# A change to a kernel

A Trainium2 kernel in raw Bass. Each change is traced through the code before it is run; then its result is given, and at the end why.

## The inputs

From the reference program:

~~~python
D_MODEL = 1024
BATCH = 1
SEQ = 256
DEPTH = 1
DEC_BATCH = 8
DEC_SEQ = 8
PAST_LEN = 2048
PAGE_SIZE = 128
H_A = 4
DK_A = 128
DV_A = 128
W_A = H_A * DV_A
CONV_W = 4
CONV_DIM = 2 * H_A * DK_A + W_A
GDN_CHUNK = 64
H_B = 4
DK_B = 64
DV_B = 128
W_B = H_B * DV_B
GK_RANK = 16
GLA_GATE_NORM = 16.0
GLA_CHUNK = 16
N_EXPERTS = 32
TOP_K = 4
D_FF = 1024
SWIGLU_LIMIT = 7.0
SWIGLU_ALPHA = 1.702
MOE_BLOCK = 128
RMS_EPS = 1e-6
IN_SIZES = (CONV_DIM, W_A, H_A, H_A, H_B * DK_B, H_B * DK_B, W_B, W_B, GK_RANK, D_MODEL, D_MODEL)
IN_DIM = sum(IN_SIZES)
kernel_name = "hybrid_gdn_gla_moe_step"
_drawn_inputs = setup_inputs
def setup_inputs(seed: int = 0) -> dict:
    key = jax.random.key(seed)
    ks = jax.random.split(key, 32)
    f32 = jnp.float32
    def nrm(k, shape, scale):
        return jax.random.normal(k, shape, f32) * scale
    L = DEPTH
    dt = jnp.exp(jax.random.uniform(ks[9], (L, H_A), f32, math.log(1e-3), math.log(1e-1)))
    return {
        "x_prompt": nrm(ks[0], (BATCH, SEQ, D_MODEL), 1.0),
        "x_sample": nrm(ks[1], (DEC_BATCH, DEC_SEQ, D_MODEL), 1.0),
        "state_gdn": nrm(ks[2], (L, DEC_BATCH, H_A, DK_A, DV_A), 0.5),
        "state_gdn_conv": nrm(ks[3], (L, DEC_BATCH, CONV_W - 1, CONV_DIM), 1.0),
        "state_gla": nrm(ks[4], (L, DEC_BATCH, H_B, DK_B, DV_B), 0.5),
        "norm1_w": 1.0 + nrm(ks[5], (L, D_MODEL), 0.02),
        "w_in": nrm(ks[6], (L, D_MODEL, IN_DIM), D_MODEL ** -0.5),
        "conv_w": nrm(ks[7], (L, CONV_W, CONV_DIM), CONV_W ** -0.5),
        "a_log": jnp.log(jax.random.uniform(ks[8], (L, H_A), f32, 1.0, 16.0)),
        "dt_bias": dt + jnp.log(-jnp.expm1(-dt)),
        "gdn_norm_w": 1.0 + nrm(ks[10], (L, DV_A), 0.02),
        "gla_gk_up": nrm(ks[11], (L, GK_RANK, H_B * DK_B), GK_RANK ** -0.5),
        "gla_gk_b": nrm(ks[12], (L, H_B * DK_B), 0.01),
        "gla_norm_w": 1.0 + nrm(ks[13], (L, DV_B), 0.02),
        "w_up_a": nrm(ks[14], (L, W_A, D_MODEL), W_A ** -0.5),
        "w_up_b": nrm(ks[15], (L, W_B, D_MODEL), W_B ** -0.5),
        "w_o": nrm(ks[16], (L, D_MODEL, D_MODEL), D_MODEL ** -0.5),
        "norm2_w": 1.0 + nrm(ks[17], (L, D_MODEL), 0.02),
        "w_router": nrm(ks[18], (L, D_MODEL, N_EXPERTS), D_MODEL ** -0.5),
        "b_router": nrm(ks[19], (L, N_EXPERTS), 0.01),
        "w_gate_up": nrm(ks[20], (L, N_EXPERTS, D_MODEL, 2 * D_FF), D_MODEL ** -0.5),
        "b_gate_up": nrm(ks[21], (L, N_EXPERTS, 2 * D_FF), 0.01),
        "w_down": nrm(ks[22], (L, N_EXPERTS, D_FF, D_MODEL), D_FF ** -0.5),
        "b_down": nrm(ks[23], (L, N_EXPERTS, D_MODEL), 0.01),
        "norm_f_w": 1.0 + nrm(ks[24], (D_MODEL,), 0.02),
    }
def setup_inputs(seed=0):
    import zlib
    import numpy as np
    out = dict(_drawn_inputs(seed))
    spreads = {}
    factors = {'gla_gk_b': 8.0, 'b_gate_up': 8.0, 'b_down': 8.0, 'norm_f_w': 2.849}
    for name, (base, spread) in spreads.items():
        noise = np.random.default_rng([zlib.crc32(name.encode()), seed]).standard_normal(out[name].shape)
        drawn = base * np.exp(spread * noise) if base else spread * noise
        out[name] = jnp.asarray(drawn.astype(out[name].dtype))
    for name, factor in factors.items():
        out[name] = (out[name] * factor).astype(out[name].dtype)
    return out
~~~

## The kernel

This version passes the check below. Parts that the changes do not touch are left out, as marked.

~~~python
from contextlib import ExitStack
import concourse.bass as bass
from concourse import mybir
F32 = mybir.dt.float32
U32 = mybir.dt.uint32
I32 = mybir.dt.int32
ALU = mybir.AluOpType
ACT = mybir.ActivationFunctionType
AX_X = mybir.AxisListType.X
D = 1024
KD = D // 128
HEADS = 4
DK_A, DV = 128, 128
DK_B = 64
QKV = 3 * HEADS * 128
QT = QKV // 128
PROMPT, BATCHES, STEPS = 256, 8, 8
TOK = PROMPT + BATCHES * STEPS
# ... lines 19 to 27 left out
SLOTS = 64
# ... lines 29 to 38 left out
GU, CHUNKS = 4, 6
# ... lines 40 to 91 left out
def build(nc, x_prompt, x_sample, state_gdn, state_gdn_conv, state_gla, norm1_w, w_in, conv_w, a_log, dt_bias,
# ... lines 93 to 95 left out
    with ExitStack() as ctx:
        def sb(name, shape, dt=F32):
            return ctx.enter_context(nc.sbuf_tensor(name, shape, dt))
        def sem(name):
            return ctx.enter_context(nc.semaphore(name))
        def flat(t, a, shape):
            n = 1
            for k in shape:
                n *= k
            v = t[:, a:a + n]
            if len(shape) == 1:
                return v
            names = "abcd"[:len(shape)]
            return v.rearrange("p (" + " ".join(names) + ") -> p " + " ".join(names),
                               **dict(zip(names[1:], shape[1:])))
# ... lines 111 to 120 left out
        cat = flat(ring, W1, (QT, CATN))
# ... lines 122 to 145 left out
        xbuf = sb("xbuf", [128, 3 * D])
        x_tm = flat(xbuf, 0, (3, D))
# ... lines 148 to 156 left out
        h2b = sb("h2b", [128, QT * TOK])
        qkv = flat(h2b, 0, (QT, TOK))
        merged = flat(h2b, 0, (2, KD, 128))
        merged_s = flat(h2b, 2 * D, (KD, 64))
        gate_b23 = flat(h2b, KD * TOK, (2, TOK))
        lgp = flat(h2b, QT * TOK - 128, (128,))
# ... lines 163 to 177 left out
        tails = flat(ring, W0 + 768, (QT, 27))
# ... lines 179 to 215 left out
        ident = sb("ident", [128, 128])
        ones = sb("ones", [128, 128])
# ... lines 218 to 231 left out
        bank = [ctx.enter_context(nc.psum_tensor(f"bank{i}", [128, 512], F32)) for i in range(8)]
        xTe = flat(zgb, 0, (KD, 2 * SLOTS))
        pre = flat(zgb, 1024, (2, 512))
        y_sl = flat(hTb, 0, (D,))
        Psel = flat(oABb, 2 * D, (3, 2 * SLOTS))
        Gsel = flat(qkgb, 3 * 512, (3, 2 * SLOTS))
        GTs = flat(hTb, 1024, (TOK,))
        hm = [flat(zgb, 2048, (4, 2, SLOTS)), flat(oABb, 0, (4, 2, SLOTS))]
# ... lines 240 to 244 left out
        h2 = flat(h2b, 0, (2, D))
        h2s = flat(h2b, 2 * D, (512,))
        xs = flat(xbuf, 2 * D, (512,))
        bdn = zgb[0:EXPERTS, D:2 * D]
        b_raw = flat(h2b, 3200, (512,))
        bcol = flat(masks, 0, (4, 128))
        n2b, nfb = oABb[:, 0:D], oABb[:, D:2 * D]
        n2s, nfs = flat(vflat, 1024, (512,)), flat(xbuf, 2 * D + 512, (512,))
# ... lines 253 to 258 stand in the diff
        wfull = [sem(f"wfull{i}") for i in range(MIX + WO)]
# ... lines 260 to 267 stand in the diff
        s_x = [sem(f"x_in{i}") for i in range(3)]
        s_rows, s_small, s_misc, s_state = (sem(n) for n in (
            "rows_in", "small_in", "misc_in", "state_in"))
        s_cst, xl_ready, xg2_ready = sem("cst_in"), sem("xl_ready"), sem("xg2_ready")
        first_ready, moe_zero, s_n2p = sem("first_ready"), sem("moe_zero"), sem("n2p_in")
        wr_ready = sem("wr_ready")
        s_x2, s_bias, s_late = sem("x_again"), sem("expert_bias_in"), sem("late_in")
# ... lines 275 to 305 left out
        def mid(ap2, n):
            return ap2.unsqueeze(1).to_broadcast([ap2.shape[0], n, ap2.shape[1]])
        def last(ap2, n):
            return ap2.unsqueeze(2).to_broadcast([ap2.shape[0], ap2.shape[1], n])
        def full(eng, name):
            b, u = PSUM_USE[name]
            eng.wait_ge(pfull[b], u + 1)
            return bank[b]
# ... lines 314 to 345 left out
        def expert_chunk(e, c):
            w, r, i = (w_gate_up, 256 * c, 2) if c < GU else (w_down, 512 * (c - GU), 4)
# ... lines 348 to 360 left out
        def _(sp):
            for s in range(2):
                sp.dma_start(x_tm[:, s, :], x_prompt[0, 128 * s:128 * s + 128, :]).then_inc(s_x[s], 16)
            sp.dma_start(x_tm[0:64, 2, :], x_sample.rearrange("b t d -> (b t) d")).then_inc(s_x[2], 16)
# ... lines 365 to 371 left out
            for i in range(MIX):
                n = panels[i].shape[1]
                sp.dma_start(slot(i).rearrange("p (k n) -> p k n", k=n), panels[i]).then_inc(wfull[i], 16)
                if i == 0:
# ... lines 376 to 378 left out
                    sp.dma_start(hb[:, 0:4], dt_bias.to_broadcast([128, 4])).then_inc(s_misc, 16)
                    sp.dma_start(hb[:, 4:8], a_log.to_broadcast([128, 4])).then_inc(s_misc, 16)
# ... lines 381 to 384 left out
            sp.dma_start(brt[:, :], b_router.to_broadcast([128, EXPERTS])).then_inc(s_misc, 16)
# ... lines 386 to 406 left out
            for j in (2, 3):
                sp.dma_start(aside_5[j - 1], end_piece(GU + 1)[:, D * j:D * j + D]).then_inc(aside_5_full, 16)
            sp.dma_start(aside_4_half, end_piece(GU)[:, D * 2 + 512:D * 3]).then_inc(aside_half_full, 16)
# ... lines 410 to 413 left out
            sp.dma_start(aside_5[0], end_piece(GU + 1)[:, D:2 * D]).then_inc(aside_5_full, 16)
# ... lines 415 to 419 left out
            for g in range(PIECES + 1, 4 * CHUNKS):
                sp.wait_ge(e_free[g % PIECES], g // PIECES)
                load(g, 0)
            def load_quad(i, final=False):
                first = (i % QUADS) * 4
                for g in range(4 * CHUNKS):
                    p = g % PIECES
                    sp.wait_ge(e_free[p], i * USES + g // PIECES)
                    if final and g == 4 * CHUNKS - 1:
# ... lines 429 to 432 left out
                    elif final and g in (2 * CHUNKS - 2, 2 * CHUNKS - 1):
                        c = g - 2 * CHUNKS + CHUNKS
                        n = 2 * D + 512 if c == GU else D
# ... lines 436 to 444 left out
            sp.dma_start(y_prompt[0, 0:128, :], x_tm[:, 0, :]).then_inc(y_out, 16)
# ... lines 446 to 449 left out
            for f in range(2):
                sp.wait_ge(fin_dve, 3 + f)
                c = slice(512 * f, 512 * f + 512)
                sp.dma_start(y_prompt[0, 128:256, c], x_tm[:, 1, c]).then_inc(y_out, 16)
# ... lines 454 to 456 left out
        def _(pool):
# ... lines 458 to 462 left out
            step(pool.memset(ident[:, :], 0.0))
            select(ident[:, :], ident[:, :], [[-1, 128]], 0, 1, ALU.not_equal, 1.0)
            step(pool.memset(ones[:, :], 1.0), consts)
            select(triu[:, :], ones[:, :], [[1, 128]], 0, -1)
            for i, b in enumerate(LEVELS[1:]):
                v = blk[:, i, :].rearrange("p (n b) -> p n b", b=b)
                o = ones[:, :].rearrange("p (n b) -> p n b", b=b)
# ... lines 470 to 473 left out
            for i in range(7):
                big = blk[:, i, :] if i < 6 else ones[:, :]
                small = blk[:, i - 1, :] if i > 0 else ident[:, :]
# ... lines 477 to 479 left out
            select(pairs[:, :], ident[:, :], [[-1, 128]], 64, 1, ALU.not_equal, 1.0)
# ... lines 481 to 491 left out
            step(pool.tensor_tensor(sel4[:, :], ident[:, 0:24], ident[:, 32:56], ALU.add))
            for g in range(2, 4):
                step(pool.tensor_tensor(sel4[:, :], sel4[:, :], ident[:, 32 * g:32 * g + 24], ALU.add))
            step(pool.tensor_tensor(sel32[:, :], ident[:, 0:32], ident[:, 32:64], ALU.add))
            for g in range(2, 4):
                step(pool.tensor_tensor(sel32[:, :], sel32[:, :], ident[:, 32 * g:32 * g + 32], ALU.add))
# ... lines 498 to 517 left out
            pool.dma_start(x_tm[:, 0:2, :], x_prompt[0].rearrange("(s p) d -> p s d", p=128)).then_inc(s_x2, 16)
# ... lines 519 to 529 left out
            pool.dma_start(n2b, norm2_w.to_broadcast([128, D])).then_inc(s_late, 16)
            for f in range(2):
                r, c = slice(64 * f, 64 * f + 64), slice(512 * f, 512 * f + 512)
                pool.dma_start(n2s[r, :], norm2_w[:, c].to_broadcast([64, 512])).then_inc(s_late, 16)
            full(pool, "lg1")
            step(pool.memset(y_sl, 0.0), moe_zero)
            step(pool.memset(GTs, 0.0), moe_zero)
            pool.wait_ge(h2_ready, 1)
# ... lines 538 to 548 stand in the diff
            seen = []
            def take(name):
                assert psum_order()[len(seen)] == name, (name, psum_order()[len(seen)])
                seen.append(name)
                b, u = PSUM_USE[name]
                if u:
                    pe.wait_ge(pfree[b], u)
                return bank[b]
# ... lines 557 to 568 left out
            def busy(n):
                for _ in range(n):
                    pe.matmul(bank[7][:, 0:128], ones[:, :], ones[:, :], start=True, stop=True)
            pe.wait_ge(consts, 2)
            busy(10)
            for s in range(3):
                if s == 1:
                    pe.wait_ge(s_rows, 16 * 6)
                    o = take("cols")
                    done(pe.transpose(o[:, 0:68], rows[0:68, :], ident[0:68, 0:68]), "cols")
                n = TILE_N[s]
                pe.wait_ge(xs_ready, s + 1)
                for f in range(2):
                    o = take(f"xT{s}{f}")
                    for k in range(4):
                        mm = pe.matmul(o[:, 128 * k:128 * k + n], x_tm[0:n, s, 512 * f + 128 * k:512 * f + 128 * k + 128],
# ... lines 585 to 590 left out
            for t in range(QT):
                panel_in(t // 2)
                done(fm(f"qkv{t}", t // 2, 128 * (t % 2), hT), f"qkv{t}")
                if t == 0:
                    pe.wait_ge(s_cst, 16)
                    o = take("cst")
                    for j in range(QT):
                        mm = pe.transpose(o[:, 24 * j:24 * j + 24], cst_rows[:, 128 * j:128 * j + 128], ident[0:24, 0:24])
# ... lines 599 to 606 left out
            def square_sums(i, src, ready, first):
                o = take(f"nrm{i}")
                for h in range(HEADS):
                    pe.wait_ge(ready, first + h + 1)
                    mm = pe.matmul(o[32 * h:32 * h + 32, 0:TOK], ones[:, 0:32], src[:, h, :], start=True, stop=True)
                done(mm, f"nrm{i}")
            def spread_roots(i, src, ready):
                pe.wait_ge(ready, i + 1)
                for h in range(HEADS):
                    o = take(f"nb{4 * i + h}")
                    done(pe.matmul(o[:, 0:TOK], ones[32 * h:32 * h + 1, :], src[32 * h:32 * h + 1, :], start=True, stop=True),
# ... lines 618 to 621 left out
            def halves(o, lhs, w, start, stop, width=512):
                for f in range(2):
                    mm = pe.matmul(o[64 * f:64 * f + 64, 0:width], lhs, w[f] if isinstance(w, list) else
                                   w[:, width * f:width * f + width], start=start, stop=stop)
                return mm
            def vb(s):
# ... lines 628 to 631 left out
                for k in range(KD if s == 2 else 0):
                    mm = halves(o, hT[:, k, PROMPT:TOK], [panel(P_VB + f, KD)[:, k, :] for f in range(2)], k == 0,
# ... lines 634 to 639 left out
            for i, src in enumerate((oA, oB)):
# ... lines 641 to 680 left out
            for s in range(3):
# ... lines 682 to 684 left out
                lhs = ones[0:n, 0:n] if s < 2 else b8[0:n, 0:n]
# ... lines 686 to 694 left out
            for s in range(3):
                n, a = TILE_N[s], TILE_0[s]
                mm = pe.matmul(o[32:32 + HEADS, a:a + n], beta[0:n, s, :], ident[0:n, 0:n], start=True, stop=True)
# ... lines 698 to 1001 left out
            def place_before(s, o):
                n = TILE_N[s]
                for r in range(0, 128, n):
                    for i, q in enumerate(TILE_ORDER[:TILE_ORDER.index(s)]):
                        pe.matmul(o[r:r + n, 0:EXPERTS], ones[0:TILE_N[q], 0:n], msk[0:TILE_N[q], q, :], start=(i == 0),
# ... lines 1007 to 1013 left out
            def count(s, o):
                return pe.matmul(o[:, 0:EXPERTS], ones[0:TILE_N[s], :], msk[0:TILE_N[s], s, :], start=(s == TILE_ORDER[0]),
                                 stop=(s == TILE_ORDER[-1]))
            def first_tokens(s, f):
                o = p3(bank[FIRST[f]], 4, 2 * SLOTS)
                pe.wait_ge(first_ready, TILE_ORDER.index(s) + 1)
                for k in range(4):
                    c = 256 * (k // 2) + k % 2
                    mm = pe.matmul(o[:, k, :], x_tm[:, s, 512 * f + c:512 * f + c + 255:2], Psel[:, s, :], start=False,
                                   stop=(s == TILE_ORDER[-1]), skip_group_check=True)
                return mm
            def sample_tokens(rows_of, banks):
                for k in range(4):
                    c = 256 * (k // 2) + k % 2
                    for f in range(2):
                        u = slice(64 * f, 64 * f + 64)
                        pe.matmul(p3(bank[banks[f]], 4, 2 * SLOTS)[:, k, :], rows_of[u, c:c + 255:2], Psel[u, 2, :],
                                  start=(k == 0), stop=False, skip_group_check=True)
            def next_tokens(s, f):
                o = p3(bank[7 - f], 4, 2 * SLOTS)
# ... lines 1034 to 1039 left out
            for k in range(KD):
                if k == KD - 1:
                    pe.wait_ge(mrg_ready, KD)
                mm = halves(o, merged_s[:, k, :], wo_slot(k // 2)[:, D * (k % 2):D * (k % 2) + D], k == 0, k == KD - 1)
# ... lines 1044 to 1052 left out
            for j in range(4):
                mm = pe.transpose(o[:, 128 * j:128 * j + 128], b_raw[:, j:512:4], ident[:, :])
# ... lines 1055 to 1096 left out
            def first_weights():
                pe.wait_ge(gate_ready, 3)
                o = take("wT")
                for s in range(3):
                    n, a = TILE_N[s], TILE_0[s]
                    mm = pe.transpose(o[0:EXPERTS, a:a + n], gate_all[0:n, s, 0:EXPERTS], ident[0:n, 0:n])
# ... lines 1103 to 1106 left out
            def turn_gates():
                for s in range(3):
                    n, a = TILE_N[s], TILE_0[s]
                    mm = pe.transpose(bank[0][:, a:a + n], Gsel[0:n, s, :], ident[0:n, 0:n])
                mm.then_inc(gt_full, 1)
            def scatter(j, b, start=True):
                if j < 4:
                    s, f = j // 2, j % 2
                    mm = pe.matmul(bank[b][:, :], GTs[:, TILE_0[s]:TILE_0[s] + 128], y_sl[:, 512 * f:512 * f + 512],
                                   start=start, stop=True)
                else:
                    mm = halves(bank[b], GTs[:, PROMPT:TOK], y_sl, True, True)
                mm.then_inc(sc_full[j], 1)
            def gate_up(x, e, i, between=None, start=False):
                for k in range(KD):
# ... lines 1122 to 1128 left out
                    for q in range(2):
                        mm = halves(bank[PRE[q]], xTe[:, k, SLOTS * x:SLOTS * x + SLOTS],
# ... lines 1131 to 1135 left out
            def turn_pre(q):
                for j in range(4):
                    mm = pe.transpose(bank[FMB[q]][:, 128 * j:128 * j + 128], pre[:, q, j:512:4], ident[:, :])
                mm.then_inc(t_full[q], 1)
            def down_chunk(x, e, i, c, start=False, final=False, aside=False):
                p, u = piece(e, c)
                if start:
                    pe.wait_ge(half_full, 16)
                if final:
                    pe.wait_ge(end_half_full, 16)
                else:
                    pe.wait_ge(e_full[p], i * (16 * USES) + (16 * u + 16))
                if aside and c == GU:
                    pe.wait_ge(aside_half_full, 16)
# ... lines 1150 to 1157 stand in the diff
                    if aside and c == GU and j >= 2:
# ... lines 1159 to 1167 stand in the diff
            def pair(i, h, start, final=False, aside=False):
                n = i * 2 + h
                if start:
                    pe.wait_ge(xg_done, 1)
                else:
                    pe.wait_ge(gtr_done, n + 1)
                    pe.wait_ge(xg_done, n * 2 + 2)
                def scatters(part):
                    if start and part == 0:
                        pe.wait_ge(gtr_done, 1)
                    if part == 0:
                        pe.wait_ge(yt_done, n * 2 + 1)
                    if part == 2:
                        pe.wait_ge(acc_done, n * 5 + 1)
                    for j in ((0, 1), (2, 3), (4,))[part]:
                        scatter(j, SC[j])
                def tokens(part):
                    if part == 0:
                        pe.wait_ge(acc_done, n * 5 + 5)
                        pe.wait_ge(p_ready, n + 1)
                        sample_tokens(h2s, (7, 6))
                    if part == 1:
                        next_tokens(0, 0)
                        next_tokens(1, 0).then_inc(g_full[7], 1)
                    if part == 2:
                        next_tokens(0, 1)
# ... lines 1194 to 1203 stand in the diff
                gate_up(0, 2 * h, i, count_last if start else scatters, start)
                if start:
                    first_weights()
                    freed(pe, "cnt")
                for q in range(2):
                    pe.wait_ge(pre_done[q], n * 2 + 1)
                    turn_pre(q)
                gate_up(1, 2 * h + 1, i, scatters if start else keep_rows if final else tokens)
                if not start and not final:
# ... lines 1213 to 1218 left out
                for c in range(GU, CHUNKS):
                    down_chunk(0, 2 * h, i, c, start and c == GU)
# ... lines 1221 to 1224 left out
                down_chunk(1, 2 * h + 1, i, GU, aside=aside)
                if start:
                    for part in range(3):
                        tokens(part)
# ... lines 1229 to 1231 left out
                down_chunk(1, 2 * h + 1, i, GU + 1, final=final, aside=aside)
# ... lines 1233 to 1244 left out
            for j in LAST:
                scatter(j, SC_END[j], j not in (2, 3))
            pe.wait_ge(fin_sq, 1)
            pe.matmul(bank[1][:, 0:1], pairs[:, :], ss[:, 2:3], start=True, stop=True).then_inc(fin_sum, 1)
        def rms_act(step, src, n, acc, signal, scratch):
            step(nc.scalar.activation(scratch, src, ACT.Square, accum_out=ss[0:n, acc:acc + 1]))
            step(nc.scalar.activation(rs[0:n, acc:acc + 1], ss[0:n, acc:acc + 1], ACT.Sqrt, scale=1.0 / D,
                                      bias=eps[0:n, :]), signal)
        @block.scalar
        def _(act):
# ... lines 1255 to 1262 left out
            for s in range(3):
                n = TILE_N[s]
                act.wait_ge(s_x[s], 16)
                rms_act(step, x_tm[0:n, s, :], n, s, rs_ready, h2b[0:n, 0:D])
# ... lines 1267 to 1282 left out
            for t in range(QT):
                o = full(act, f"qkv{t}")
                step(nc.scalar.copy(cat[:, t, 3:CATS], o[:, 0:PROMPT]))
                v = cat[:, t, CATS:CATN].rearrange("p (b w) -> p b w", w=3 + STEPS)[:, :, 3:]
                free(nc.scalar.copy(v, o[:, PROMPT:TOK].rearrange("p (b w) -> p b w", w=STEPS)), f"qkv{t}")
                if t >= 2:
                    silu_conv(t - 2)
            silu_conv(QT - 2)
            silu_conv(QT - 1)
            o = full(act, "ab")
            free(nc.scalar.copy(abT[:, :], o[:, 0:TOK]), "ab")
            for i, dst in enumerate((oA, oB)):
# ... lines 1295 to 1300 left out
            free(nc.scalar.copy(lrT[:, :], o[0:RANK, 0:TOK]), "lr")
# ... lines 1302 to 1308 left out
            step(A(ek[:, :, :], ek[:, :, :], ACT.Ln, bias=ones[:, 0:1]), la_act)
            act.wait_ge(ab_mid, 1)
            step(A(soft[:, :, :], absu[:, :, :], ACT.Exp, scale=-1.0))
            step(A(soft[:, :, :], soft[:, :, :], ACT.Ln, bias=ones[:, 0:1]))
# ... lines 1313 to 1315 left out
            for t in range(2):
                o = full(act, f"kb{t}")
                free(nc.scalar.copy(kb3[:, t, :], o[:, 0:TOK]), f"kb{t}")
# ... lines 1319 to 1326 left out
            def take_vb(s):
                n = TILE_N[s]
                o = full(act, f"vb{s}")
                if s < 2:
                    free(nc.scalar.copy(vTM[0:n, s, :], o[0:n, :]), f"vb{s}")
                else:
                    step(nc.scalar.copy(vTM[0:64, s, 0:256], o[0:64, 0:256]))
                    free(nc.scalar.copy(vTM[0:64, s, 256:512], o[64:128, 0:256]), f"vb{s}")
# ... lines 1335 to 1340 left out
            free(nc.scalar.copy(gb_rows[0:HEADS], o[0:HEADS, 0:TOK]), "gbr")
            o = full(act, "bbr")
            free(nc.scalar.copy(gb_rows[32:32 + HEADS], o[32:32 + HEADS, 0:TOK]), "bbr")
# ... lines 1344 to 1371 left out
            def gla_rows(s):
                n, a = TILE_N[s], TILE_0[s]
                for r in range(2):
                    o = p3(full(act, f"ob{s}{r}"), 2, 128)
                    free(nc.scalar.copy(oB_r[:, r, :, a:a + n], o[:, :, 0:n]), f"ob{s}{r}")
            for s in range(3):
                n = TILE_N[s]
                o = full(act, f"gT{s}")
                free(nc.scalar.copy(kdG[s][0:n, :], o[0:n, 0:256]), f"gT{s}")
# ... lines 1381 to 1384 left out
            step(nc.scalar.copy(Slp[0:64, :, :], o[0:64, :, 0:128]))
            free(nc.scalar.copy(Slp[64:128, :, :], o[64:128, :, 128:256]), "gs0")
# ... lines 1387 to 1394 left out
            def evac(name, dst, n, w=128):
                o = p3(full(act, name), HEADS, 128)
                free(nc.scalar.copy(dst, o[0:n, :, 0:w]), name)
            for s in range(3):
                n = TILE_N[s]
                o = p3(full(act, f"t2{s}"), HEADS, 64)
                free(nc.scalar.copy(T_[0:n, s, :, :], o[0:n, :, :]), f"t2{s}")
            silu_gate(3)
            for b in LEVELS[1:]:
                for s in range(3):
                    if b in levels_of(s):
                        u = slice(0, TILE_N[s]) if b < 64 else slice(64, 128)
                        o = p3(full(act, f"X{s}{b}"), HEADS, 64)
                        free(nc.scalar.copy(X1[u, s, :, :], o[u, :, :]), f"X{s}{b}")
# ... lines 1409 to 1437 left out
            def first_half(s):
                freed(act, f"wo{s}0")
                square(x_tm[:, s, 0:512], 6 + s)
                step(A(half_ms[:, s:s + 1], ss[:, 6 + s:7 + s], ACT.Identity, scale=1.0 / D, bias=eps[:, :]))
            def second_half(s):
                freed(act, f"wo{s}1")
                square(x_tm[:, s, 512:D], 3 + s)
                step(A(rs[:, 3 + s:4 + s], ss[:, 3 + s:4 + s], ACT.Sqrt, scale=1.0 / D, bias=half_ms[:, s:s + 1]), x2_rs)
            def take_x2(s, f):
                a = TILE_0[s]
                if s == 2:
                    o = p3(full(act, "hT2"), 4, 128)
                    step(nc.scalar.copy(hT[:, 0:4, a:a + 64], o[:, :, 0:64]))
                    free(nc.scalar.copy(hT[:, 4:8, a:a + 64], o[:, :, 64:128]), "hT2")
                else:
                    o = p3(full(act, f"hT{s}{f}"), 4, 128)
                    free(nc.scalar.copy(hT[:, 4 * f:4 * f + 4, a:a + 128], o[:, :, :]), f"hT{s}{f}")
            def take_turned(s):
                n = TILE_N[s]
                o = full(act, f"lp{s}")
                free(nc.scalar.copy(lgp[:, 0:n], o[:, 0:n]), f"lp{s}")
# ... lines 1459 to 1466 left out
            free(A(rs[:, 5:6], o[:, 0:1], ACT.Sqrt, scale=1.0 / D, bias=eps[:, :]), "x2s")
# ... lines 1468 to 1471 left out
            free(nc.scalar.copy(bcol, p3(o, 4, 128)), "bgu")
            take_x2(0, 0)
            take_x2(0, 1)
            for i, s in enumerate(TILE_ORDER):
# ... lines 1476 to 1487 left out
            step(nc.scalar.copy(y_sl[0:EXPERTS, :], bdn), yt_done)
            def link(ins, s, value):
                ins.then_inc(s, 1)
                act.wait_ge(s, value)
            def take_tokens(f, value, done):
                act.wait_ge(g_full[7 - f], value)
                link(nc.scalar.copy(xTe[:, 4 * f:4 * f + 4, :], p3(bank[7 - f], 4, 128)), xg_done, done)
# ... lines 1495 to 1497 left out
            def take_pre(x, n, e, i):
                emptied_piece(e, i, GU - 1)
                link(nc.scalar.copy(pre[:, 0, :], bank[PRE[0]][:, :]), pre_done[0], n * 2 + (x + 1))
            def sigmoid(x, n):
                act.wait_ge(pre_sig, n * 2 + (x + 1))
                link(A(sbuf_[:, :, :, :], gbuf[:, :, :, :], ACT.Sigmoid, scale=ALPHA), sg_ready, n * 2 + (x + 1))
            def take_y(x, n, e, i, final=False):
                emptied_piece(e, i, CHUNKS - 1)
                if final:
                    link(nc.scalar.copy(y_sl[SLOTS * x:SLOTS * x + SLOTS, 0:512], bank[DN[x]][0:64, :]), yt_done,
                         n * 2 + (x + 2))
                for f in range(0 if final else 2):
                    ins = nc.scalar.copy(y_sl[SLOTS * x:SLOTS * x + SLOTS, 512 * f:512 * f + 512],
                                         bank[DN[x]][64 * f:64 * f + 64, :])
                    if f == 0:
                        link(ins, m_act, n * 3 + (x + 2))
                    else:
                        link(ins, yt_done, n * 2 + (x + 2))
            def pair(i, h, start=False, final=False):
                n = i * 2 + h
                link(A(rs[:, 7:8], eps[:, :], ACT.Sigmoid), m_act, n * 3 + 1)
                take_pre(0, n, 2 * h, i)
                if start:
# ... lines 1521 to 1526 stand in the diff
                if not final:
                    take_tokens(0, n + 2, n * 2 + 3)
                if not start:
                    sigmoid(1, n)
                if not final:
                    take_tokens(1, n + 2, n * 2 + 4)
                act.wait_ge(gt_full, n + 1)
                link(nc.scalar.copy(GTs[:, :], bank[0][:, 0:TOK]), gtr_done, n + 2)
                take_y(0, n, 2 * h, i)
                if final:
                    link(A(rs[:, 7:8], eps[:, :], ACT.Sqrt), m_act, n * 3 + 3)
                take_y(1, n, 2 * h + 1, i, final)
# ... lines 1539 to 1545 left out
            for h in range(2):
                pair(end, h, final=h == 1)
# ... lines 1548 to 1550 left out
            rms_act(step, x_tm[:, 0, :], 128, 0, fin_act, zgb[:, 0:D])
            act.wait_ge(fin_sum, 1)
            step(A(rs[:, 2:3], bank[1][:, 0:1], ACT.Sqrt, scale=1.0 / D, bias=eps[:, :]), fin_act)
            for f in range(2):
                act.wait_ge(sc_full[2 + f], end * 2 + 3)
                step(A(zgb[:, 0:512], bank[SC_END[2 + f]][:, :], ACT.Square, accum_out=ss[:, 1 + 5 * f:2 + 5 * f]))
                if f == 0:
                    step(A(half_ms[:, 0:1], ss[:, 1:2], ACT.Identity, scale=1.0 / D, bias=eps[:, :]))
            step(A(rs[:, 1:2], ss[:, 6:7], ACT.Sqrt, scale=1.0 / D, bias=half_ms[:, 0:1]), fin_act)
        @block.vector
        def _(dve):
            step, free = chain(dve, dve_c)
            V = nc.vector
            TTo, TS, STT = V.tensor_tensor, V.tensor_scalar, V.scalar_tensor_tensor
            step(V.memset(kdf[:, :, :], 0.0))
            step(V.memset(w_small[:, :, 24:32], 0.0))
            def rows_scaled(s):
                n = TILE_N[s]
                dve.wait_ge(rs_ready, s + 1)
                step(V.reciprocal(rs[0:n, s:s + 1], rs[0:n, s:s + 1]))
                step(TS(rs_diag[0:n, s, 0:n], ident[0:n, 0:n], rs[0:n, s:s + 1], None, ALU.mult), xs_ready)
# ... lines 1572 to 1579 left out
            step(V.memset(cat[:, :, 0:3], 0.0))
            rows_scaled(1)
            o = full(dve, "cols")
            free(V.tensor_copy(cols[:, 0:68], o[:, 0:68]), "cols")
# ... lines 1584 to 1589 left out
            free(V.tensor_copy(v, o[:, 0:24 * QT].rearrange("p (t b w) -> p t b w", t=QT, w=3)), "cst")
            for t in range(QT):
# ... lines 1592 to 1596 left out
                for j in range(1, 4):
                    step(STT(out=c, in0=cat[:, t, j:j + CONVN], scalar=cols[:, 8 + QT * j + t:9 + QT * j + t], in1=c,
                             op0=ALU.mult, op1=ALU.add), conv_done if j == 3 else None)
            step(V.tensor_copy(tails[:, :, 0:3], cat[:, :, PROMPT:PROMPT + 3]))
            v = cat[:, :, CATS:CATN].rearrange("p t (b w) -> p t b w", w=3 + STEPS)[:, :, :, STEPS:]
            step(V.tensor_copy(tails[:, :, 3:27].rearrange("p t (b w) -> p t b w", w=3), v), tails_ready)
            dve.wait_ge(consts, 3)
            o = full(dve, "abt")
            step(V.tensor_copy(ab[:, 0:2, :], p3(o, 2, 8)))
            free(V.tensor_copy(ab[0:64, 2, :], o[0:64, 16:24]), "abt")
# ... lines 1607 to 1616 left out
            step(V.memset(vTM[64:128, 2, :], 0.0))
            step(V.memset(ATg[64:128, 2, :, :], 0.0))
# ... lines 1619 to 1622 left out
            for t in range(2):
                step(V.tensor_tensor_scan(G3[:, t, :], rst[:, :], eq[:, t, :], 0.0, ALU.mult, ALU.add))
# ... lines 1625 to 1627 left out
            def differences(parts, signal):
                for i, (a, w, b, r) in enumerate(parts):
                    g = blocks(G3, a, w, b)
                    ref = g[:, :, :, r:r + 1].to_broadcast([128, 2, w // b, b])
# ... lines 1632 to 1668 left out
            step(V.reciprocal(beta[:, :, :], beta[:, :, :]), g_ready)
# ... lines 1670 to 1727 left out
            dve.wait_ge(silu_done, QT)
# ... lines 1729 to 1832 left out
            def add_rows(name, s, f):
                o = full(dve, name)
                v = x_tm[:, s, 512 * f:512 * f + 512]
                free(TTo(v, v, o[:, :], ALU.add), name)
            def inverse_rms(s):
# ... lines 1838 to 1841 left out
                step(V.reciprocal(rs[:, 3 + s:4 + s], rs[:, 3 + s:4 + s]))
            def norm_rows(s):
                v, w, out = (x_tm[:, s, :], n2b[:, :], h2[:, s, :]) if s < 2 else (xs, n2s, h2s)
                step(STT(out=out, in0=v, scalar=rs[:, 3 + s:4 + s], in1=w, op0=ALU.mult, op1=ALU.mult),
                     h2_ready if s == 2 else None)
            def top4(s):
# ... lines 1848 to 1850 left out
                step(V.max(rt8[:, s, :], lgt[:, s, :]))
                step(V.max_index(ri8[:, s, :], rt8[:, s, :], lgt[:, s, :]))
                step(V.tensor_copy(rif[:, s, :], ri8[:, s, :]))
                step(TTo(chosen[:, :, :], mid(iota[:, 0:EXPERTS], TOP), last(rif[:, s, 0:TOP], EXPERTS), ALU.is_equal))
                step(V.reduce_sum(msk[:, s, :], chosen[:, :, :].rearrange("p k e -> p e k"), AX_X), mask_ready)
# ... lines 1856 to 1863 left out
            def gates(s):
                dve.wait_ge(route_exp, TILE_ORDER.index(s) + 1)
                step(V.reciprocal(rneg[:, s, 1:2], rneg[:, s, 1:2]))
# ... lines 1867 to 1871 left out
            step(V.memset(gate_all[:, :, :], 0.0))
            step(V.memset(slot_all[:, :, :], -1.0))
# ... lines 1874 to 1888 left out
            free(V.tensor_copy(hT[:, 4:8, 128:256], o), "hT11")
# ... lines 1890 to 1892 left out
            def link(ins, s, value):
                ins.then_inc(s, 1)
                dve.wait_ge(s, value)
            def one_hot(dst, x, col):
                c = slot_all[:, :, bass.ds(col, 1)].to_broadcast([128, 3, SLOTS])
                return TTo(dst[:, :, SLOTS * x:SLOTS * x + SLOTS], mid(iota1[:, :], 3), c, ALU.is_equal)
            dve.wait_ge(s_n2p, 16)
            for f in range(2):
                dve.wait_ge(xt_full[f], 1)
                step(TTo(xTe[:, 4 * f:4 * f + 4, :], p3(bank[FIRST[f]], 4, 128), last(n2p[:, 4 * f:4 * f + 4], 128), ALU.mult),
# ... lines 1903 to 1909 left out
            free(V.reduce_max(cmax[:, 0:1], o[:, 0:EXPERTS], AX_X), "cnt")
            step(TS(cmax[:, 1:1 + ROUNDS], iota[:, 0:ROUNDS], float(SLOTS), cmax[:, 0:1], ALU.mult, ALU.is_lt))
            step(V.reduce_sum(cmax[:, 6:7], cmax[:, 1:1 + ROUNDS], AX_X))
            step(TS(nit[:, 0:1], cmax[:, 6:7], float(QUADS), -1.0, ALU.mult, ALU.add), cnt_ready)
            for s in range(3):
                more = gate_all[:, s, EXPERTS:EXPERTS * ROUNDS].rearrange("p (r e) -> p r e", e=EXPERTS)
                step(V.tensor_copy(more, mid(gate_all[:, s, 0:EXPERTS], ROUNDS - 1)))
# ... lines 1917 to 1920 left out
            def scattered(n, j, b, i):
                dve.wait_ge(sc_full[j], n + 1)
                v = x_tm[:, j // 2, 512 * (j % 2):512 * (j % 2) + 512] if j < 4 else xs
                link(TTo(v, v, bank[b][:, :], ALU.add), acc_done, n * 5 + i)
            def pair(q, hh, start=False, final=False):
                n = q * 2 + hh
                k = [0]
                def inner(ins):
                    k[0] += 1
                    link(ins, m_dve, n * CH + k[0])
                if not final:
# ... lines 1932 to 1934 left out
                    link(one_hot(Psel, 1, n * 2 + 3), p_ready, n + 1)
# ... lines 1936 to 1939 left out
                for y in range(2):
                    inner(one_hot(Gsel, y, n * 2 + y))
                    g = gate_all[:, :, bass.ds(n * 2 + y, 1)].to_broadcast([128, 3, SLOTS])
                    part = Gsel[:, :, SLOTS * y:SLOTS * y + SLOTS]
                    if y == 0:
                        inner(TTo(part, part, g, ALU.mult))
                    else:
                        link(TTo(part, part, g, ALU.mult), gm_ready, n + 1)
                for x in range(2):
                    for j in range(5 if x == start else 0):
                        scattered(n, j, SC[j], j + 1)
                    p, u = piece(2 * hh + x, GU - 1)
                    dve.wait_ge(e_free[p], q * USES + (u + 1))
                    link(V.tensor_copy(pre[:, 1, :], bank[PRE[1]][:, :]), pre_done[1], n * 2 + (x + 1))
                    e = (q % QUADS) * 2 + hh
                    for dst, b, c0 in ((gbuf, FMB[0], 0), (ubuf, FMB[1], 2)):
                        bias = bcol[:, :, bass.ds(e * 8 + (4 * x + c0), 2)]
                        bias = bias.unsqueeze(3).to_broadcast([128, 4, 2, SLOTS])
                        src = bank[b][:, :].rearrange("p (j h t) -> p j h t", j=4, h=2)
                        dve.wait_ge(t_full[b - FMB[0]], n * 2 + (x + 1))
                        inner(TTo(dst[:, :, :, :], src, bias, ALU.add))
                        if c0 == 0:
                            link(TS(gbuf[:, :, :, :], gbuf[:, :, :, :], LIMIT, None, ALU.min), pre_sig, n * 2 + (x + 1))
                    inner(TS(ubuf[:, :, :, :], ubuf[:, :, :, :], LIMIT, -LIMIT, ALU.min, ALU.max))
                    inner(STT(out=ubuf[:, :, :, :], in0=ubuf[:, :, :, :], scalar=1.0, in1=gbuf[:, :, :, :], op0=ALU.add,
# ... lines 1965 to 1970 stand in the diff
            end = dve.value_load(nit[0:1, 0:1], min_val=QUADS - 1, max_val=QUADS * ROUNDS - 1)
            with dve.Fori(1, end) as q:
                for hh in range(2):
                    pair(q, hh)
            for hh in range(2):
                pair(end, hh, final=hh == 1)
            p, u = piece(3, CHUNKS - 1)
            dve.wait_ge(e_free[p], end * USES + (u + 1))
# ... lines 1979 to 1985 stand in the diff
                if s == 1:
                    for f in range(2):
                        c = slice(512 * f, 512 * f + 512)
                        step(STT(out=x_tm[:, 1, c], in0=bank[SC_END[2 + f]][:, :], scalar=rs[:, 1:2], in1=nfb[:, c],
                                 op0=ALU.mult, op1=ALU.mult), fin_dve)
                else:
                    v, w = (x_tm[:, s, :], nfb) if s < 2 else (xs, nfs)
                    step(STT(out=v, in0=v, scalar=rs[:, s:s + 1], in1=w, op0=ALU.mult, op1=ALU.mult), fin_dve)
_INS = ["x_prompt", "x_sample", "state_gdn", "state_gdn_conv", "state_gla", "norm1_w", "w_in", "conv_w", "a_log",
        "dt_bias", "gdn_norm_w", "gla_gk_up", "gla_gk_b", "gla_norm_w", "w_up_a", "w_up_b", "w_o", "norm2_w",
        "w_router", "b_router", "w_gate_up", "b_gate_up", "w_down", "b_down", "norm_f_w"]
_OUTS = [(1, PROMPT, D), (BATCHES, STEPS, D), (1, 1, HEADS, DK_A, DV), (1, 1, 3, QKV), (1, 1, HEADS, DK_B, DV),
         (1, BATCHES, HEADS, DK_A, DV), (1, BATCHES, 3, QKV), (1, BATCHES, HEADS, DK_B, DV)]
def kernel(**inputs):
# ... lines 2000 to 2009 left out
    for i, shape in enumerate(_OUTS):
# ... lines 2011 to 2014 left out
~~~

## The check

Each version is built for the chip and then run in the instruction-level simulator with its race detector on. The run must end, and the outputs must be finite and agree with the reference within bounds. A version can fail by a data race, a semaphore race, a deadlock, NaN or inf, wrong values, a read of memory that it has not written, or a refusal by the build. The simulator fills memory that was never written with NaN and refuses most reads of bytes that still belong to an earlier tile.

## Change 1, to the kernel above

~~~diff
--- before.py
+++ after.py
@@ -253,6 +253,7 @@
         aside_5 = [flat(hTb, 1536, (D,)), oABb[:, D:2 * D], flat(h2b, 2 * D + 512, (D,))]
         aside_4 = [oABb[:, 512:D], flat(vflat, 1024, (512,))]
         aside_4_half = flat(xbuf, 2 * D + 512, (512,))
+        nf_row = flat(h2b, QT * TOK - 256, (256,))
         PRE, FMB, DN, FIRST = (0, 1), (2, 3), (4, 5), (4, 7)
         SC, SC_END = [7, 6, 5, 4, 7], [2, 3, 7, 6, 0]
         LAST = [4, 0, 1, 2, 3]
@@ -260,8 +261,9 @@
         e_full = [sem(f"piece_full{p}") for p in range(PIECES)]
         e_free = [sem(f"piece_free{p}") for p in range(PIECES)]
         half_free, half_full = sem("first_half_free"), sem("first_half_full")
-        aside_5_full, aside_4_full, aside_half_full, aside_read, s_fin = (sem(n) for n in (
-            "aside_second_piece", "aside_first_piece", "aside_first_piece_half", "aside_read", "final_weights_in"))
+        aside_5_full, aside_4_full, aside_half_full, s_fin = (sem(n) for n in (
+            "aside_second_piece", "aside_first_piece", "aside_first_piece_half", "final_weights_in"))
+        nf_spread, nf_act, nf_dve = sem("final_weights_spread"), sem("final_weights_act"), sem("final_weights_dve")
         end_half_full, y_half = sem("last_half_full"), sem("last_result_half")
         pfull = [sem(f"pfull{i}") for i in range(8)]
         pfree = [sem(f"pfree{i}") for i in range(8)]
@@ -538,11 +540,8 @@
             for f in range(2):
                 a = 3 * D + 512 * f
                 pool.dma_start(aside_4[f], end_piece(GU)[:, a:a + 512]).then_inc(aside_4_full, 16)
-            pool.wait_ge(aside_read, 1)
-            pool.dma_start(nfb, norm_f_w.rearrange("(a d) -> a d", a=1).to_broadcast([128, D])).then_inc(s_fin, 16)
-            for f in range(2):
-                r, c = slice(64 * f, 64 * f + 64), slice(512 * f, 512 * f + 512)
-                pool.dma_start(nfs[r, :], norm_f_w.rearrange("(a d) -> a d", a=1)[:, c].to_broadcast([64, 512])
+            for g in range(4):
+                pool.dma_start(nf_row[32 * g:32 * g + 1, :], norm_f_w.rearrange("(a d) -> a d", a=1)[:, 256 * g:256 * g + 256]
                                ).then_inc(s_fin, 16)
         @block.tensor
         def _(pe):
@@ -1150,8 +1149,7 @@
                     pe.wait_ge(aside_4_full, 32)
                 if aside and c == GU + 1:
                     pe.wait_ge(aside_5_full, 48)
-                order = [1, 2, 3, 0] if aside and c == GU + 1 else range(4)
-                for k, j in enumerate(order):
+                for j in range(4):
                     if final and j == 2:
                         pe.wait_ge(e_full[p], i * (16 * USES) + (16 * u + 16))
                     w = chunk(p)[:, D * j:D * j + D]
@@ -1159,9 +1157,7 @@
                         w = [w[:, 0:512], aside_4_half] if j == 2 else aside_4
                     if aside and c == GU + 1 and j >= 1:
                         w = aside_5[j - 1]
-                    mm = halves(bank[DN[x]], hm[x][:, j, c - GU, :], w, c == GU and k == 0, c == CHUNKS - 1 and k == 3)
-                    if aside and c == GU + 1 and k == 2:
-                        mm.then_inc(aside_read, 1)
+                    mm = halves(bank[DN[x]], hm[x][:, j, c - GU, :], w, c == GU and j == 0, c == CHUNKS - 1 and j == 3)
                 mm.then_inc(e_free[p], 1)
             for b in range(8):
                 pe.wait_ge(pfree[b], max(u for nm, (bb, u) in PSUM_USE.items() if bb == b and nm not in ("wT", "cnt")) + 1)
@@ -1194,10 +1190,19 @@
                 def keep_rows(part):
                     if part == 0:
                         pe.wait_ge(acc_done, n * 5 + 5)
-                    if part < 2:
-                        j = 2 + part
-                        pe.matmul(bank[SC_END[j]][:, :], ident[:, :], x_tm[:, 1, 512 * part:512 * part + 512], start=True,
-                                  stop=False)
+                        pe.wait_ge(s_fin, 64)
+                        for g in (0, 2, 1, 3):
+                            if g == 1:
+                                pe.wait_ge(nf_spread, 2)
+                            u, c = slice(32 * g, 32 * g + 1), 256 * (g % 2)
+                            pe.matmul(bank[SC_END[2 + g // 2]][:, c:c + 256], ones[u, :], nf_row[u, :], start=True, stop=True
+                                      ).then_inc(nf_spread, 1)
+                    if part == 2:
+                        pe.wait_ge(nf_act, 2)
+                        pe.wait_ge(nf_dve, 2)
+                        for f in range(2):
+                            pe.matmul(bank[SC_END[2 + f]][:, :], ident[:, :], x_tm[:, 1, 512 * f:512 * f + 512], start=True,
+                                      stop=False)
                 def count_last(part):
                     if part == 0:
                         done(count(1, cnt), "cnt")
@@ -1521,6 +1526,11 @@
                     o = full(act, "wT")
                     link(nc.scalar.copy(GTs[0:EXPERTS, :], o[0:EXPERTS, 0:TOK]), gtr_done, 1)
                 sigmoid(0, n)
+                if final:
+                    act.wait_ge(nf_spread, 4)
+                    b = bank[SC_END[2]]
+                    link(nc.scalar.copy(nfb[:, 0:512], b[:, :]), nf_act, 1)
+                    link(nc.scalar.copy(nfs[0:64, :], b[0:64, :]), nf_act, 2)
                 take_pre(1, n, 2 * h + 1, i)
                 if start:
                     sigmoid(1, n)
@@ -1965,6 +1975,11 @@
                               op1=ALU.mult))
                     dve.wait_ge(sg_ready, n * 2 + (x + 1))
                     link(TTo(hm[x], ubuf[:, :, :, :], sbuf_[:, :, :, :], ALU.mult), hm_ready, n * 2 + (x + 1))
+                    if final and x == 0:
+                        dve.wait_ge(nf_spread, 4)
+                        b = bank[SC_END[3]]
+                        link(V.tensor_copy(nfb[:, 512:D], b[:, :]), nf_dve, 1)
+                        link(V.tensor_copy(nfs[64:128, :], b[64:128, :]), nf_dve, 2)
                 assert k[0] == CH - final, k
             for hh in range(2):
                 pair(0, hh, hh == 0)
@@ -1979,7 +1994,6 @@
             step(V.tensor_copy(y_sl[SLOTS:2 * SLOTS, 512:D], bank[DN[1]][64:128, :]), y_half)
             for i, j in enumerate(LAST[:3]):
                 scattered(end * 2 + 2, j, SC_END[j], i + 1)
-            dve.wait_ge(s_fin, 48)
             for i, s in enumerate((0, 2, 1)):
                 dve.wait_ge(fin_act, i + 1)
                 step(V.reciprocal(rs[:, s:s + 1], rs[:, s:s + 1]))
~~~

### Trace

1. The diff, hunk by hunk.
- Hunk 1: new view `nf_row` = `h2b` columns 3584..3840 (`QT * TOK` = 3840).
- Hunk 2: `aside_read` goes; `nf_spread`, `nf_act`, `nf_dve` come.
- Hunk 3: Pool's wait on `aside_read` and its loads of `nfb`/`nfs` become four one-partition loads into `nf_row`, 16 each on `s_fin`.
- Hunks 4 and 5: `down_chunk` uses the plain order j = 0..3; the `aside_read` increment goes.
- Hunk 6: `keep_rows` part 0 spreads the weights into banks `SC_END[2]`, `SC_END[3]` (7 and 6); the identity matmuls move from parts 0 and 1 to part 2.
- Hunk 7: ACT copies bank 7 to `nfb[:, 0:512]` and `nfs[0:64]`.
- Hunk 8: DVE copies bank 6 to `nfb[:, 512:D]` and `nfs[64:128]`.
- Hunk 9: `dve.wait_ge(s_fin, 48)` goes.

2. Does `nf_row` overlap live bytes? `aside_5[2]` is 2560..3584 and ends exactly at its start. `h2` and `h2s` end at 2560. `b_raw` is 3200..3712 and `lgp` is 3712..3840, so both overlap it. The four partitions written are 0, 32, 64 and 96.
 The last readers of `lgp` should be the router matmuls named `lg…`; the body that reads it is left out. Pool passes `full(pool, "lg1")` and then `pool.wait_ge(h2_ready, 1)` before these DMAs. Tile 1 appears to be the last: the same wait guards `pool.memset(GTs, 0.0)` over `hTb`, and `hT11` is the last `hT` evacuation printed. `b_raw` is transposed on PE for `bgu`, which ACT empties before `take_x2(0, 0)`, so ahead of `lg1`. The Trainium skill's PSUM page says matmuls complete in program order, so lg1's completion covers those earlier reads. The homes of `gbuf`, `ubuf` and `sbuf_` are left out; no printed line writes 3584..3840 later.

3. The loads. Each is `nf_row[32g:32g+1, :]` from a [1, 256] slice of `norm_f_w`, with no cast. The total is 4 * 16 = 64, and PE waits `s_fin` 64, the full count. As the DMA page warns, partial counts prove nothing; here only the whole is used.

4. Is `nfb` overwritten while it still holds expert weights? `nfb` is `oABb[:, D:2*D]`, which is `aside_5[1]`; `nfs` is `aside_4_half`. Which pair has `aside`? The call is left out, but `load_quad` shortens pieces g = 10 and 11 when final, that is chunks 4 and 5 of expert 1 of the quad: pair (end, h = 0), x = 1. The final pair is h = 1. So PE reads the aside buffers before it enters the final pair, and the copies wait `nf_spread` 4, counted by later PE matmuls. In-order completion of matmuls closes this without `aside_read`. The aside DMAs themselves were awaited by PE through `aside_5_full` 48 and `aside_half_full` 16.

5. Plain j order in `down_chunk`. For c = GU+1, j = 0 reads `chunk(p)` after the `e_full` wait, and j = 1..3 read `aside_5[0..2]` after 48. Start is at c = GU, j = 0; stop at c = CHUNKS-1, j = 3. The same four products are summed.

6. Spread matmuls: operands and banks. K = 1, lhsT `ones[32g:32g+1, :]`, rhs `nf_row[32g:32g+1, :]`, at partitions 0, 32, 64 and 96, all legal row starts. Order is g = 0, 2, 1, 3:
- g = 0: bank 7, columns 0..256, weights 0..256.
- g = 2: bank 6, columns 0..256, weights 512..768.
- wait `nf_spread` 2.
- g = 1: bank 7, columns 256..512, weights 256..512.
- g = 3: bank 6, columns 256..512, weights 768..1024.

 Could two row tiles write one bank at once, which the PSUM page says raises an error? g = 0 and g = 1 share bank 7 with different row tiles, but the wait on 2 needs both earlier matmuls complete. g = 2 and g = 3 are covered alike. Only those two can have counted by then, so the wait is unambiguous. `start=True` on g = 1 clears bits, not data, so columns 0..256 stay readable.

7. Are banks 7 and 6 empty at part 0? In the final pair n = 2*end + 1. `gate_up(0, …, scatters)` puts scatters in `SC` = 7, 6, 5, 4, 7; DVE drains all five at x = 0, since `x == start` with start False, reaching `acc_done` n*5+5. Part 0 waits exactly that. The earlier token contents of 7 and 6 were taken by ACT before `xg_done` n*2+2, awaited at pair entry. Nothing else reads these banks then.

8. Can the new waits form a cycle? PE in gate_up(1): part 0 needs `acc_done` and `s_fin`; part 2 needs `nf_act` 2 and `nf_dve` 2. ACT reaches its copies after `sigmoid(0, n)`, which needs `pre_sig` n*2+1 from DVE. DVE gives that after `t_full`, from `turn_pre`, issued before gate_up(1). DVE reaches its copies after `sg_ready` n*2+1 from that sigmoid. Both then need `nf_spread` 4 from part 0, which waits for nothing that comes after these copies. ACT's next `take_pre(1)` waits for the end of gate_up(1), but stands after the copies. DVE's x = 1 work also stands after. No cycle. The calling lines of `between` are left out, but `scatters` and `tokens` use parts 0, 1 and 2, so part 2 runs.

9. The identity matmuls in part 2. They overwrite banks 7 and 6 with `start=True` over all 512 columns, after all four copies have finished. In these copies ACT touches bank 7 and DVE bank 6, never the same bank. `x_tm[:, 1, :]` was last changed by the drained scatters (j = 2, 3). The end scatters with j in (2, 3) use start False and so accumulate on it, as intended. Writes of final results to `x_tm[:, 1]` come after `fin_act`.

10. Who orders the final reads of `nfb` and `nfs`? DVE's own halves are closed by its `link` on `nf_dve`. ACT's halves: `link` makes ACT itself wait for `nf_act` 1 and 2, and later ACT instructions increment `fin_act`, on which DVE waits before each final STT. That carries the order, so the lost `s_fin` wait is not needed. Values: rows 0..64 of `nfs` get weights 0..512, rows 64..128 get 512..1024, the old layout; 1.0 times a weight preserves it.

11. Counters: the copies use their own semaphores, so `m_act` and `m_dve` totals and `assert k[0] == CH - final` stay. Net growth is two semaphores; the full total is left out. PSUM reads on ACT and DVE are fp32, start partitions 0 and 64, legal.

12. Weighing: no fault was followed to a failure. The riskiest access is the write of `nfb` and `nfs` over the aside weights, closed by `act.wait_ge(nf_spread, 4)` and its DVE twin behind in-order PE reads; next is `nf_row` over `lgp`, closed by `full(pool, "lg1")`. Residual doubt lies in left-out aliases of `h2b`. The forecast is that the version should pass.

Verdict before the run: it passes the check (chance of passing: 85 in 100).

### Result

The version passed the check. It also gave the right result on a Trainium2 chip.

## Why change 1 passed

A near version failed with a data race:

~~~text
PsumBankConflict: PSUM bank conflict (core 0): PE WRITE(bank7) and the earlier PE WRITE(bank7) both use PSUM bank 7, partitions 0-31, and nothing orders them: the earlier instruction is PE instruction #3419 and engine PE is only synchronized with PE instructions through #3402. PSUM collision: two Tensor Engine matmuls from different row tiles (stationary operands at SBUF partitions 0 and 32, tiling mode 32x128) write the same PSUM bank quadrant (partitions 0-127 and 0-127) without ordering. The PE array runs different row tiles of one tiling mode concurrently; on trn2 this is NRT error 1004 (PSUM_COLLISION) at 4 or more fp32 columns per matmul and silently wrong sums at 1-2 columns.
[cut]
~~~

From that version to this one:

~~~diff
--- before.py
+++ after.py
@@ -1192,8 +1192,10 @@
                         pe.wait_ge(acc_done, n * 5 + 5)
                         pe.wait_ge(s_fin, 64)
-                        for g in range(4):
+                        for g in (0, 2, 1, 3):
+                            if g == 1:
+                                pe.wait_ge(nf_spread, 2)
                             u, c = slice(32 * g, 32 * g + 1), 256 * (g % 2)
-                            mm = pe.matmul(bank[SC_END[2 + g // 2]][:, c:c + 256], ones[u, :], nf_row[u, :], start=True, stop=True)
-                        mm.then_inc(nf_spread, 1)
+                            pe.matmul(bank[SC_END[2 + g // 2]][:, c:c + 256], ones[u, :], nf_row[u, :], start=True, stop=True
+                                      ).then_inc(nf_spread, 1)
                     if part == 2:
                         pe.wait_ge(nf_act, 2)
@@ -1526,5 +1528,5 @@
                 sigmoid(0, n)
                 if final:
-                    act.wait_ge(nf_spread, 1)
+                    act.wait_ge(nf_spread, 4)
                     b = bank[SC_END[2]]
                     link(nc.scalar.copy(nfb[:, 0:512], b[:, :]), nf_act, 1)
@@ -1975,5 +1977,5 @@
                     link(TTo(hm[x], ubuf[:, :, :, :], sbuf_[:, :, :, :], ALU.mult), hm_ready, n * 2 + (x + 1))
                     if final and x == 0:
-                        dve.wait_ge(nf_spread, 1)
+                        dve.wait_ge(nf_spread, 4)
                         b = bank[SC_END[3]]
                         link(V.tensor_copy(nfb[:, 512:D], b[:, :]), nf_dve, 1)
~~~

The place where it could most easily have broken is the spread of the final-norm weights in `keep_rows`. The four K = 1 matmuls read `ones[u, :]` and `nf_row[u, :]` at partitions 0, 32, 64 and 96, so each runs in a different row tile, and two of them write each bank: rows 0 and 32 write bank 7, rows 64 and 96 write bank 6.

The near version issued them with `for g in range(4)` and one increment after the last. Its message names two matmuls with stationary operands at partitions 0 and 32, both writing bank 7, with nothing ordering them; those are g = 0 and g = 1. Disjoint columns did not help. The rule stands in the message and on the PSUM page: different row tiles may not access one PSUM bank at the same time, and software must order them.

In this version the order is `(0, 2, 1, 3)`, each matmul increments `nf_spread`, and `pe.wait_ge(nf_spread, 2)` stands before g = 1. Only g = 0 and g = 2 can have counted by then, so both are complete before either bank is written again. The two left free to overlap, 0 with 2 and 1 with 3, write different banks. The copies on ACT and DVE wait for 4, so they read after all four writes.

The trace in hindsight. The forecast was right. Step 6 decided it: it asked whether two row tiles could write one bank at once and closed that with the wait on 2, the very line the near version lacks. Step 2 leaned on left-out readers of `lgp` and took `lg1` as the last router tile from indirect signs; step 8 leaned on the left-out calls of `between`; step 4 inferred the `aside` pair from `load_quad`. The clean run with the race detector reported no conflict at these places, and the right result on the chip agrees.

To carry over. When K = 1 matmuls of one tiling mode take their operands from different 32-partition row groups and write the same PSUM bank quadrant, even in disjoint columns, check that a wait or an explicit drain orders each pair that shares it; issue order on PE is not enough.
